# A change to a kernel

A Trainium2 kernel in Tile. Each change is traced through the code before it is run; then its result is given, and at the end why.

## The inputs

From the reference program:

~~~python
D_MODEL = 1024
BATCH = 1
SEQ = 256
DEPTH = 2
HEAD_DIM = 64
Q_BLOCK = 128
MIX_W = 256
N_BRANCH = 4
SB_HEADS = 4
NSA_HEADS = 4
NSA_GATES = 3
CMP_LEN = 32
CMP_STRIDE = 16
SEL_LEN = 64
SEL_TOPK = 16
WINDOW = 512
RET_HEADS = 4
RET_CHUNK = 128
GLA_HEADS = 4
GLA_DK = 32
GLA_DV = 64
GLA_LOWRANK = 16
GLA_TAU = 16.0
GLA_CHUNK = 64
PEER_HEADS = 8
N_KEYS = 128
N_EXPERTS = N_KEYS * N_KEYS
PEER_TOPK = 16
PEER_QDIM = 256
PEER_BLOCK = 128
DN_ALPHA = (2 * DEPTH) ** 0.25
DN_BETA = (8 * DEPTH) ** -0.25
LN_EPS = 1e-5
NEG = -1e30
IN_WIDTHS = (
    MIX_W, MIX_W, MIX_W,
    NSA_HEADS * HEAD_DIM,
    HEAD_DIM, HEAD_DIM, HEAD_DIM, HEAD_DIM, HEAD_DIM, HEAD_DIM,
    NSA_HEADS * NSA_GATES,
    MIX_W, MIX_W, MIX_W, MIX_W,
    GLA_HEADS * GLA_DK, GLA_HEADS * GLA_DK,
    GLA_HEADS * GLA_DV, GLA_HEADS * GLA_DV,
    GLA_LOWRANK,
    N_BRANCH * D_MODEL,
)
IN_TOTAL = sum(IN_WIDTHS)
kernel_name = 'hybrid_sb_nsa_ret_gla_peer_deepnorm'
def setup_inputs(seed: int = 0) -> dict:
    key = jax.random.key(seed)
    ks = jax.random.split(key, 24)
    f32 = jnp.float32
    L = DEPTH
    def nrm(k, shape, scale):
        return jax.random.normal(k, shape, f32) * scale
    return {
        'x': nrm(ks[0], (BATCH, SEQ, D_MODEL), 1.0),
        'ln_in_g': 1.0 + nrm(ks[1], (D_MODEL,), 0.02),
        'ln_in_b': nrm(ks[2], (D_MODEL,), 0.02),
        'w_in': nrm(ks[3], (L, D_MODEL, IN_TOTAL), D_MODEL ** -0.5),
        'nsa_cmp_pos': nrm(ks[4], (L, CMP_LEN, HEAD_DIM), 0.1),
        'nsa_cmp_wk': nrm(ks[5], (L, CMP_LEN * HEAD_DIM, HEAD_DIM), (CMP_LEN * HEAD_DIM) ** -0.5),
        'nsa_cmp_wv': nrm(ks[6], (L, CMP_LEN * HEAD_DIM, HEAD_DIM), (CMP_LEN * HEAD_DIM) ** -0.5),
        'ret_gn_g': 1.0 + nrm(ks[7], (L, MIX_W), 0.02),
        'ret_gn_b': nrm(ks[8], (L, MIX_W), 0.02),
        'gla_w_alpha': nrm(ks[9], (L, GLA_LOWRANK, GLA_HEADS * GLA_DK), GLA_LOWRANK ** -0.5),
        'gla_b_alpha': nrm(ks[10], (L, GLA_HEADS * GLA_DK), 0.1),
        'gla_norm_g': 1.0 + nrm(ks[11], (L, GLA_HEADS * GLA_DV), 0.02),
        'w_branch': nrm(ks[12], (L, N_BRANCH, MIX_W, D_MODEL), DN_BETA * MIX_W ** -0.5),
        'w_out': nrm(ks[13], (L, D_MODEL, D_MODEL), DN_BETA * D_MODEL ** -0.5),
        'ln1_g': 1.0 + nrm(ks[14], (L, D_MODEL), 0.02),
        'ln1_b': nrm(ks[15], (L, D_MODEL), 0.02),
        'peer_wq': nrm(ks[16], (L, D_MODEL, PEER_HEADS * PEER_QDIM), D_MODEL ** -0.5),
        'peer_keys': nrm(ks[17], (L, PEER_HEADS, 2, N_KEYS, PEER_QDIM // 2), (PEER_QDIM // 2) ** -0.5),
        'peer_u': nrm(ks[18], (L, N_EXPERTS, D_MODEL), D_MODEL ** -0.5),
        'peer_v': nrm(ks[19], (L, N_EXPERTS, D_MODEL), DN_BETA * PEER_HEADS ** -0.5),
        'ln2_g': 1.0 + nrm(ks[20], (L, D_MODEL), 0.02),
        'ln2_b': nrm(ks[21], (L, D_MODEL), 0.02),
    }
def setup_inputs(seed=0):
    import zlib
    import numpy as np
    out = dict(_drawn_inputs(seed))
    spreads = {}
    factors = {'nsa_cmp_pos': 5.289,
     'ret_gn_g': 25.381,
     'ret_gn_b': 25.373,
     'gla_w_alpha': 4.853,
     'gla_b_alpha': 8.0,
     'gla_norm_g': 24.595,
     'nsa_cmp_wk': 3.246}
    for name, (base, spread) in spreads.items():
        noise = np.random.default_rng([zlib.crc32(name.encode()), seed]).standard_normal(out[name].shape)
        drawn = base * np.exp(spread * noise) if base else spread * noise
        out[name] = jnp.asarray(drawn.astype(out[name].dtype))
    for name, factor in factors.items():
        out[name] = (out[name] * factor).astype(out[name].dtype)
    return out
~~~

## The kernel

This version passes the check below. Parts that the changes do not touch are left out, as marked.

~~~python
import math
from contextlib import ExitStack, nullcontext
import numpy as np
import concourse.bass as bass
import concourse.tile as tile
from concourse import mybir
from concourse._compat import with_exitstack
F32 = mybir.dt.float32
F32R = mybir.dt.float32r
F16 = mybir.dt.float16
I32 = mybir.dt.int32
U32 = mybir.dt.uint32
AF = mybir.ActivationFunctionType
ALU = mybir.AluOpType
AX = mybir.AxisListType
PSUM = bass.MemoryType.PSUM
P = 128
S = 256
D = 1024
ND = D // P
DEPTH = 2
ALPHA = (2 * DEPTH) ** 0.25
EPS = 1e-5
NEG = -1e30
NB = 128
RUNS = [16, 8, 5, 4, 3, 2, 2, 2] + [1] * 8
NCAND = sum(RUNS)
N_T = 18
PIECES = (((0, 512), (512, 1024)), ((0, 512), (512, 768), (768, 1024)))
GSCALE = 2.0 ** 15
TG = 64
TD = S - TG
NP = P // 2
AHEAD = 6
_parts = [
    ("glat", 9 * 128), ("ones", 128),
    ("sbmask", 128), ("sbbias", 128), ("negtri", 128), ("negones", 128),
    ("nd", 256), ("cmpb", 2 * 4 * 15), ("anyc", 2), ("sel", 128),
    ("ret", 4 * 256),
]
GROUPS = {"a": ("glat", "ones"), "b": ("sbmask", "sbbias", "negtri", "negones"),
          "c": ("nd", "cmpb", "anyc", "sel"), "d": ("ret",)}
COFF = {}
_o = 0
# ... lines 45 to 47 left out
CWID = _o
def make_consts():
    c = np.zeros((P, CWID), np.float64)
    def put(name, a):
        o, w = COFF[name]
        c[: a.shape[0], o:o + w] = a.reshape(a.shape[0], w)
    i = np.arange(P)
    s_, t_ = i[:, None], i[None, :]
    strict = (s_ < t_).astype(np.float64)
    put("sbmask", strict)
    put("sbbias", np.where(strict > 0, 0.0, NEG))
    put("negtri", -(s_ >= t_).astype(np.float64))
    put("negones", -np.ones((P, P)))
    ret = np.zeros((P, 4, 256))
    for h in range(4):
        lg = math.log1p(-(2.0 ** (-5.0 - h)))
        dg = np.where(t_ >= s_, np.exp(lg * np.maximum(t_ - s_, 0)), 0.0) * 0.125
        ret[:, h, :128] = dg
        ret[:, h, 128:] = np.exp(lg * (t_ + 128 - s_)) * 0.125
    put("ret", ret)
    glat = np.zeros((P, 9, P))
    for j in range(7):
        m = 1 << j
        ref = (t_ // (2 * m)) * 2 * m + m - 1
        upper = (t_ // m) % 2 == 1
        glat[:, j] = np.where(upper, (s_ > ref) & (s_ <= t_), (s_ > t_) & (s_ <= ref)) / 16.0
    glat[:, 7] = (s_ > t_) / 16.0
    glat[:, 8] = (s_ <= t_) / 16.0
    put("glat", glat)
    cmpb = np.zeros((P, 2, 4, 15))
    for h in range(4):
        sl = 2.0 ** (-8.0 * (h + 1) / 4)
        for tb in range(2):
            dc = (i[:, None] + 128 * tb) - (np.arange(15)[None, :] * 16 + 31)
            cmpb[:, tb, h] = np.where(dc >= 0, -sl * dc, NEG)
    ts_ = np.arange(256)[None, :] - (i[:, None] + 128)
    put("nd", np.where(ts_ <= 0, ts_, 1e2 * NEG))
    put("cmpb", cmpb)
    put("anyc", np.stack([(i >= 31), np.ones(P)], axis=1).astype(np.float64))
    sel = np.zeros((15, 128))
    for h in range(4):
        for k in range(15):
            sel[k, h * 32 + k] = 1.0
    put("sel", sel)
    put("ones", np.ones((P, 128)))
    masks = np.zeros((P, 7, 64), np.int32)
# ... lines 94 to 97 left out
    iota = np.tile(np.arange(128, dtype=np.float32), (P, 1))
    small = np.concatenate([np.eye(P, dtype=np.float32), iota], axis=1)
    return c.astype(np.float32), masks.reshape(P, 7 * 64), small
def lay_out(x, ln_in_g, ln_in_b, w_in, nsa_cmp_pos, nsa_cmp_wk, nsa_cmp_wv, ret_gn_g, ret_gn_b,
            gla_w_alpha, gla_b_alpha, gla_norm_g, w_branch, w_out, ln1_g, ln1_b,
            peer_wq, peer_keys, peer_u, peer_v, ln2_g, ln2_b):
    A = lambda v: np.ascontiguousarray(np.asarray(v))
    w_in = A(w_in)
    L = w_in.shape[0]
    r = lambda a, n: list(range(a, a + n))
    cols = []
    cols += r(2572, 128) + r(2444, 128)
# ... lines 110 to 139 left out
def trunk(ctx: ExitStack, tc: tile.TileContext, a: dict, out: bass.AP):
    nc = tc.nc
    L = a["wt"].shape[0]
    mm = nc.tensor.matmul
# ... lines 144 to 147 left out
    root = ctx.enter_context(tc.tile_pool(name="root", bufs=1))
    stream = ctx.enter_context(tc.tile_pool(name="stream", bufs=3))
    psr = ctx.enter_context(tc.tile_pool(name="psr", bufs=2, space=PSUM))
    psa = ctx.enter_context(tc.tile_pool(name="psa", bufs=2, space=PSUM))
    psb = [None]
    nx = [None, None]
    def open_nx(l):
        nx[1] = ExitStack()
        nx[0] = nx[1].enter_context(tc.tile_pool(name=f"nx{l}", bufs=1, side="right", reuse_waits="tile"))
    tiny = ctx.enter_context(tc.tile_pool(name="tiny", bufs=2))
    small = root.tile([P, 256], F32, name="small")
    identr = small[:, 0:128]
    iota = small[:, 128:256]
    onec = root.tile([P, 1], F32, name="onec")
    nc.vector.memset(onec, 1.0)
    mhalf = root.tile([P, 8], F32, name="mhalf")
    nc.vector.memset(mhalf, -0.5)
    row_ = root.tile([P, 1], F32, name="row_")
    x_sb = root.tile([P, 2, D], F32, name="x_sb")
    dram = ctx.enter_context(tc.tile_pool(name="dram", bufs=1, space=bass.MemoryType.DRAM))
    xh = root.tile([P, ND, S], F32R, name="xh")
    xl = root.tile([P, ND, S], F32R, name="xl")
    def bank(name):
        return psr.tile([P, 512], F32, tag="rot", name=name)
    def abank(name):
        return psa.tile([P, 512], F32, tag="att", name=name)
    def two(name):
        return psb[0].tile([P, 2, 512], F32, tag="two", name=name)
    def split(raw, hi, lo, pool=False):
        act(hi, raw, AF.Copy)
        if pool:
            nc.gpsimd.tensor_tensor(lo, raw, hi.bitcast(F32), op=ALU.subtract)
        else:
            last_lo[0] = tt(lo, raw, hi.bitcast(F32), op=ALU.subtract)
    last_lo, last_mm, ln_end = [None], [None], [None]
    def unit(src, shape=(P, D), pool=False, where=None, raws=None):
        raw = (raws or stream).tile(list(shape), F32, tag="raw", name="raw")
        nc.sync.dma_start(raw, src)
        hi = (where or stream).tile(list(shape), F32R, tag="hi", name="hi")
        lo = (where or stream).tile(list(shape), F32R, tag="lo", name="lo")
        split(raw, hi, lo, pool)
        return hi, lo
    def ahead(src, w, pool=False, ks_=range(4)):
        return [unit(src[k2], (P, 2, w), pool and k2 > 1, nx[0] if k2 == 3 else None) for k2 in ks_]
    def rows(us, o, w, ks_=(0, 1, 2, 3), tbs=(0, 1)):
        for tb in tbs:
            sl = slice(tb * P, (tb + 1) * P)
            for k2, (hi, lo) in zip(ks_, us):
                for j in range(2):
                    k = 2 * k2 + j
                    mm(o[:, tb, :w], xh[:, k, sl], hi[:, j, :], start=k == 0, stop=False)
                    mm(o[:, tb, :w], xh[:, k, sl], lo[:, j, :], start=False, stop=False)
                    last_mm[0] = mm(o[:, tb, :w], xl[:, k, sl], hi[:, j, :], start=False, stop=k == ND - 1)
    def three(o, ah, al, bh, bl, start, stop):
        mm(o, ah, bh, start=start, stop=False)
        mm(o, ah, bl, start=False, stop=False)
        return mm(o, al, bh, start=False, stop=stop)
    def tblock(src, o, pool=False, fresh=False):
        hi, lo = unit(src, (P, ND, P), pool)
        if fresh:
            for n, (w, x_) in enumerate(((hi, xh), (lo, xh), (hi, xl))):
                for k in range(ND):
                    last_mm[0] = mm(o, w[:, k, :], x_[:, k, :], start=n == 0 and k == 0, stop=n == 2 and k == ND - 1)
            return
        for k in range(ND):
            last_mm[0] = three(o, hi[:, k, :], lo[:, k, :], xh[:, k, :], xl[:, k, :], k == 0, k == ND - 1)
    def rsqrt_eps(var, shape, tag):
        v = tiny.tile(shape, F32, tag=tag + "v", name=tag + "v")
        nc.gpsimd.tensor_scalar(v, var, EPS, None, op0=ALU.add)
        nc.gpsimd.tensor_tensor(v, v, mhalf[:, :shape[1]], op=ALU.pow)
        return v
    def layer_norm(get, src, g_src, b_src, pool, last=None):
        g = pool.tile([P, D], F32, tag="lng", name="lng", bufs=1)
        b = pool.tile([P, D], F32, tag="lnb", name="lnb", bufs=1)
        for t_, s_ in ((g, g_src), (b, b_src)):
            nc.sync.dma_start(t_, bass.AP(tensor=s_.tensor, offset=s_.offset, ap=[[0, P], [1, D]]))
        def block(tb):
            st = tiny.tile([P, 4, 6], F32, tag="lnst", name="lnst")
            with tc.issue_after(ln_end[0].ins) if tb else nullcontext():
                for c0, c1 in PIECES[tb]:
                    r = get(tb, c0, c1)
                    for q in range(c0 // 256, c1 // 256):
                        nc.vector.bn_stats(st[:, q, :], r[:, 256 * q - c0:256 * q + 256 - c0])
            mv = tiny.tile([P, 2], F32, tag="lnmv", name="lnmv")
            nc.vector.bn_aggr(mv, st)
            rs = rsqrt_eps(mv[:, 1:2], [P, 1], "ln")
            for k in range(2):
                c = slice(k * 512, k * 512 + 512)
                xt = x_sb[:, tb, c]
                stt(xt, src[:, tb, c], mv[:, 0:1], g[:, c], op0=ALU.subtract, op1=ALU.mult)
                ln_end[0] = stt(xt, xt, rs, b[:, c], op0=ALU.mult, op1=ALU.add)
                if last is not None:
                    nc.sync.dma_start(last[tb * P:(tb + 1) * P, c], xt)
            def turn():
                with tc.issue_after(last_mm[0].ins) if last_mm[0] else nullcontext():
                    for k in range(2):
                        pt = abank("pt")
                        for i in range(4):
                            nc.tensor.transpose(pt[:, i * P:(i + 1) * P], x_sb[:, tb, (4 * k + i) * P:(4 * k + i + 1) * P], identr)
                        ptv = pt.rearrange("p (k t) -> p k t", k=4)
                        h_ = xh[:, 4 * k:4 * k + 4, tb * P:(tb + 1) * P]
                        l_ = xl[:, 4 * k:4 * k + 4, tb * P:(tb + 1) * P]
                        act(h_, ptv, AF.Copy)
                        tt(l_, ptv, h_.bitcast(F32), op=ALU.subtract)
            return turn
        return block
    def residual(y):
        def get(tb, c0, c1):
            xt = x_sb[:, tb, c0:c1]
            stt(xt, xt, ALPHA, y[tb][c0 // 512][:, c0 % 512:c0 % 512 + c1 - c0], op0=ALU.mult, op1=ALU.add)
            return xt
        return get, x_sb
    def natural(y, parts, first, last, tbs=(0, 1), at=None):
        for tb in tbs:
            sl = slice(tb * P, (tb + 1) * P)
            head = [(n, c0, c0 + 512) for n in range(len(parts) - 2 if last and tb == 0 else 0) for c0 in (0, 512)]
            for n, c0, c1 in head + [(n, *c) for c in PIECES[tb if last else 0] for n in range(len(head) // 2, len(parts))]:
                ah, al, hi, lo = parts[n]
                o = y[tb][c0 // 512][:, c0 % 512:c0 % 512 + c1 - c0]
                begin = first and n == 0 and c0 % 512 == 0
                mm(o, ah[:, sl], hi[:, c0:c1], start=begin, stop=False, skip_group_check=True)
                mm(o, ah[:, sl], lo[:, c0:c1], start=False, stop=False, skip_group_check=True)
                last_mm[0] = mm(o, al[:, sl], hi[:, c0:c1], start=False, stop=last and n == len(parts) - 1, skip_group_check=True)
                if at and at[0] == (c0, n):
                    at[1]()
    def accumulators(es, name):
        py = es.enter_context(tc.tile_pool(name=name, bufs=1, space=PSUM, reuse_waits="tile"))
        return [[py.tile([P, 512], F32, name=f"y{tb}{h}") for h in range(2)] for tb in range(2)]
    def mixing(l, us, turn):
        with ExitStack() as es:
            mg = es.enter_context(tc.tile_pool(name=f"mg{l}", bufs=1, side="right"))
            mix = mg.tile([P, ND, S], F32, name="mix")
            mh = mg.tile([P, ND, S], F32R, name="mh")
            ml = mg.tile([P, ND, S], F32R, name="ml")
            eb = es.enter_context(ExitStack())
            psb[0] = eb.enter_context(tc.tile_pool(name=f"psb{l}", bufs=2, space=PSUM, reuse_waits="tile"))
            at = eb.enter_context(tc.tile_pool(name=f"at{l}", bufs=1, reuse_waits="tile"))
            tmp = eb.enter_context(tc.tile_pool(name=f"tmp{l}", bufs=1, reuse_waits="tile"))
            late = eb.enter_context(tc.tile_pool(name=f"late{l}", bufs=1, reuse_waits="tile"))
            last_exp = [None]
            tc.keep_in_program_order(nc.scalar.preload_act_table_set("natural_log_exp_and_others"))
            def proj(b0, dst, scale=1.0):
                n = dst.shape[1] if len(dst.shape) == 3 else 1
                o = []
                def step(j):
                    if j == 0:
                        o.append(bank("o_t"))
                    tblock(a["wt"][l, b0 + j], o[0][:, j * S:(j + 1) * S])
                    if j == n - 1:
                        act(dst, o[0][:, :n * S].rearrange("p (j t) -> p j t", j=n) if n > 1 else o[0][:, :S], AF.Copy, scale=scale)
                return [lambda j=j: step(j) for j in range(n)]
            def new(name, n=2):
                return at.tile([P, n, S] if n > 1 else [P, S], F32, name=name)
            v1 = at.tile([P, 2, 512], F32, name="v1")
            v2 = at.tile([P, 2, 412], F32, name="v2")
            def interleave(dense, thin, rate):
                due = 0.0
                for d in dense:
                    d()
                    due += rate
                    with tc.issue_after(last_mm[0].ins):
                        while due >= 1 and next(thin, 0) != 0:
                            due -= 1
                with tc.issue_after(last_mm[0].ins):
                    for _ in thin:
                        pass
            def silu(raw):
                sg = tmp.tile([P, 2, S], F32, tag="sg", name="sg")
                with tc.issue_after(last_exp[0].ins):
                    act(sg, raw, AF.Sigmoid)
                nc.gpsimd.tensor_tensor(raw, raw, sg, op=ALU.mult)
            oT = {}
            def out_split(n, src):
                hi = late.tile([P, 2, S], F32R, tag="oh", name="oh", bufs=3)
                lo = late.tile([P, 2, S], F32R, tag="ol", name="ol", bufs=3)
                split(src, hi, lo)
                oT[n] = (hi, lo)
            gates, ends = {}, {}
            def gate_steps(n, func=AF.Sigmoid):
                gates[n] = late.tile([P, ND, S], F32, tag="gates", name="gates", bufs=2)
                o = []
                def step(j):
                    if j % 2 == 0:
                        o.append(bank("o_m"))
                    tblock(a["wt"][l, N_T + 8 * n + j], o[-1][:, (j % 2) * S:(j % 2 + 1) * S])
                    if j % 2:
                        with tc.issue_after(last_exp[0].ins) if func is AF.Sigmoid else nullcontext():
                            act(gates[n][:, j - 1:j + 1, :], o[-1].rearrange("p (j t) -> p j t", j=2), func)
                return [lambda j=j: step(j) for j in range(ND)]
            first = []
            wo_us = []
            def merge(n):
                us = [unit(a["wbr"][l, n, c]) for c in range(2)]
                if n == 2:
                    wo_us.append(unit(a["wout"][l, 0]))
                oh, ol = oT[n]
                per = 2 if n == 2 else 4
                for d0 in range(0, ND, per):
                    if n == 2:
                        o = (bank, abank)[d0 // 2 % 2]("o_p")
                    else:
                        o = two("o_p").rearrange("p r c -> p (r c)")
                    for i in range(per):
# ... lines 351 to 361 left out
                    tt(g_, ov, g_, op=ALU.mult)
                    (nc.gpsimd.tensor_tensor if n != 2 else tt)(m_, m_, g_, op=ALU.add)
                    if n == 2:
                        split(m_, mh[:, sl, :], ml[:, sl, :])
                first.append(n)
            def stick_breaking():
                ob = abank("ob")
                obv = ob.rearrange("p (j t) -> p j t", j=2)
                for hb in range(2):
# ... lines 371 to 377 left out
                    e = tmp.tile([P, 2, 384], F32, tag="sbe", name="sbe")
# ... lines 379 to 381 left out
                    sp = tmp.tile([P, 2, 384], F32, tag="sbsp", name="sbsp")
# ... lines 383 to 404 left out
            def nsa():
                blk = []
                for src, nm in ((kc0, "bk"), (vc0, "bv")):
                    b_ = at.tile([P, 16, 15], F32, name=nm)
                    sv = src.rearrange("p (b i j) -> p b i j", b=16, i=8)
                    for j in range(2):
                        rows = slice(64 * j, 64 * j + 64)
# ... lines 412 to 419 left out
                kcT = at.tile([P, 15], F32, name="kcT")
# ... lines 421 to 427 left out
                vc = at.tile([15, 64], F32, name="vc")
                act(vc, cv[:15, :64], AF.Copy)
                cr = abank("cr")
                mm(cr[:, :64], C("sel")[:15, :], vc, start=True, stop=True)
                vbd = at.tile([P, 2, P], F32, name="vbd")
                nc.vector.memset(vbd, 0.0)
# ... lines 434 to 437 left out
                E, O = ce[:, 0, :], ce[:, 1, :]
                pc = at.tile([P, 2, 4, 32], F32, name="pc")
# ... lines 440 to 453 left out
                mx = tiny.tile([P, 8], F32, tag="cmx", name="cmx")
# ... lines 455 to 457 left out
                sm = tiny.tile([P, 8], F32, tag="csm", name="csm")
# ... lines 459 to 468 left out
                pcT = at.tile([P, S], F32, name="pcT")
# ... lines 470 to 477 left out
                for br, kT in enumerate((ks, kw)):
                    pT = tmp.tile([P, 2, 4, S], F32, tag="w8", name="npT")
                    for tb in range(2):
                        w_ = (tb + 1) * P
                        sc = tmp.tile([P, 4, w_], F32, tag=f"w{2 * tb + 2}", name="nsc")
# ... lines 483 to 491 left out
                        mx = tiny.tile([P, 4], F32, tag="nmx", name="nmx")
                        nc.vector.tensor_reduce(mx, sc, axis=AX.X, op=ALU.max, negate=True)
                        sm = tiny.tile([P, 4], F32, tag="nsm", name="nsm")
# ... lines 495 to 511 left out
            def finish(n, og, sil_t, gi, bi):
# ... lines 513 to 516 left out
                y = tmp.tile([P, 2, S], F32, tag="fy", name="fy")
                ptv = pt.rearrange("p (c t) -> p c t", c=2)
                for c in range(2):
                    if bi is not None:
                        ts(y[:, c], ptv[:, c], chan[:, gi, c:c + 1], chan[:, bi, c:c + 1], op0=ALU.mult, op1=ALU.add)
                    else:
# ... lines 523 to 525 left out
            def retention():
# ... lines 527 to 529 left out
                for hb in range(2):
# ... lines 531 to 536 left out
                    w = tmp.tile([P, 2, 384], F32, tag="sbe", name="rw")
# ... lines 538 to 547 left out
                og = tmp.tile([P, 2, 4, 64], F32, tag="og", name="og")
                act(og, ov, AF.Copy)
                ogv = og.rearrange("p b h d -> p (b h) d")
                st = tiny.tile([P, 8, 6], F32, tag="rst", name="rst")
                mv = tiny.tile([P, 8, 2], F32, tag="rmv", name="rmv")
# ... lines 553 to 559 left out
            def gla():
# ... lines 561 to 565 left out
                e = tmp.tile([P, S], F32, tag="gae", name="gae")
# ... lines 567 to 569 left out
                ls = at.tile([P, 2, P], F32, name="ls")
                stt(ls.rearrange("p b k -> p (b k)"), x0[:, :S], 0.0, e, op0=ALU.min, op1=ALU.subtract)
                yield
                T = C("glat").rearrange("p (j t) -> p j t", j=9)
                qkf = [late.tile([P, 2, 8, P], F32, tag="gates", name=nm, bufs=2) for nm in ("qf", "kf")]
                qf, kf = ([t_[:, tb] for tb in range(2)] for t_ in qkf)
                for tb in range(2):
                    sl = slice(tb * P, (tb + 1) * P)
                    f = tmp.tile([P, 8, P], F32, tag="w4", name="gf")
# ... lines 579 to 587 left out
                atts = [at.tile([P, 4, P], F32, name=f"att{tb}") for tb in range(2)]
                atto = at.tile([P, 4, P], F32, name="atto")
                def upper(ap, j):
                    return ap.rearrange("p (g u r) -> p g u r", u=2, r=1 << j)[:, :, 1, :]
                def level(big, c0, tb, hs, j):
                    m = 1 << j
                    for hi_, h in enumerate(hs):
                        rows = slice(32 * h, 32 * h + 32)
                        mm(big[:, hi_, c0:c0 + 64].rearrange("p (g r) -> p g r", r=m), kf[tb][rows, j, :], upper(qf[tb][rows, j, :], j),
                           start=True, stop=True, tile_position=(32 * h, 0))
                def place(big, c0, tb, hs, j):
                    m = 1 << j
                    for hi_, h in enumerate(hs):
                        nc.vector.copy_predicated(upper(atts[tb][:, h, :], j), masks[:, j, :].rearrange("p (g r) -> p g r", r=m),
                                                  big[:, hi_, c0:c0 + 64].rearrange("p (g r) -> p g r", r=m))
# ... lines 603 to 638 left out
                sq = tmp.tile([P, 8, 64], F32, tag="w2", name="gsq")
                act(sq, o.rearrange("p (g d) -> p g d", g=8), AF.Square)
                ms = tiny.tile([P, 8], F32, tag="gms", name="gms")
# ... lines 642 to 644 left out
                og = tmp.tile([P, 2, 4, 64], F32, tag="og", name="og2")
# ... lines 646 to 657 left out
            def load_consts(k):
                o = COFF[GROUPS[k][0]][0]
                w = sum(COFF[n][1] for n in GROUPS[k])
                t_ = at.tile([P, w], F32, name="cs" + k)
                nc.sync.dma_start(t_, a["consts"][:, o:o + w])
                for n in GROUPS[k]:
                    cst[n] = t_[:, COFF[n][0] - o:COFF[n][0] - o + COFF[n][1]]
            C = lambda n: cst[n]
            ident = identr
            load_consts("a")
            wal = at.tile([16, P], F32, name="wal")
            nc.sync.dma_start(wal, a["walpha"][l])
            bal = at.tile([1, P], F32, name="bal")
            nc.sync.dma_start(bal, a["balpha"][l])
            masks = at.tile([P, 7, 64], I32, name="masks")
            nc.sync.dma_start(masks, a["masks"].rearrange("p (j t) -> p j t", j=7))
            chan = at.tile([P, 3, 2], F32, name="chan")
            nc.sync.dma_start(chan, a["chan"][l])
            lrT = at.tile([16, S], F32, name="lrT")
# ... lines 677 to 680 left out
            ng = at.tile([P, 2, 12], F32, name="ng")
# ... lines 682 to 688 left out
            pos = at.tile([P, 16], F32, name="pos")
            o1 = []
            def wide(k2):
                if k2 == 0:
                    o1.append(two("o_n"))
                rows([unit(a["wn1"][l, k2], (P, 2, 512))], o1[0], 512, (k2,))
                if k2 == 3:
                    act(v1, o1[0], AF.Copy)
            def halves():
                for t_, src, r0 in ((kc0, kv, 0), (vc0, kv, 64), (ks, kk, 0), (kw, kk, 64)):
                    for q in (0, 64):
                        nc.sync.dma_start(t_[q:q + 64, :], src[r0:r0 + 64, :])
                load_consts("d")
                for nm, tag in (("wk", "w8"), ("wv", "w4")):
                    wkv.append(tmp.tile([P, 16, 64], F32, tag=tag, name=nm))
                    nc.sync.dma_start(wkv[-1], a[nm][l])
            def loads():
                load_consts("b")
                load_consts("c")
                nc.sync.dma_start(pos, a["pos"][l])
            def both(f, g):
                return lambda: (f(), g())
# ... lines 711 to 716 left out
            def thin():
                for f in (gla, stick_breaking, nsa, retention):
                    yield from f()
                    if f is gla:
                        dense_3.extend(gate_steps(3, AF.Copy))
            dense_3 = []
            def all_dense():
                yield from dense
                assert dense_3
                yield from dense_3
            interleave(all_dense(), thin(), 1.25)
            silu(silg)
            silu(silr)
            with tc.issue_after(last_exp[0].ins):
                act(gates[3], gates[3], AF.Sigmoid)
            with tc.issue_after(last_mm[0].ins):
                ends[3]()
            run = lambda fs: [f() for f in fs]
# ... lines 735 to 739 left out
            run(g2[:4])
            with tc.issue_after(last_mm[0].ins):
                ends[2]()
            merge(1)
# ... lines 744 to 746 left out
            mg2 = es.enter_context(tc.tile_pool(name=f"mg2{l}", bufs=1, reuse_waits="tile"))
            y = accumulators(es, f"pyo{l}")
            wo = es.enter_context(tc.tile_pool(name=f"wo{l}", bufs=ND - 1, reuse_waits="tile"))
            wr = es.enter_context(tc.tile_pool(name=f"wr{l}", bufs=4, reuse_waits="tile"))
            ln = layer_norm(*residual(y), a["ln1_g"][l], a["ln1_b"][l], mg2)
            us = wo_us + [unit(a["wout"][l, k], pool=k % 2 == 1, where=wo, raws=wr) for k in range(1, ND)]
            parts = [(mh[:, k, :], ml[:, k, :], *us[k]) for k in range(ND)]
            us = ahead(a["wq0"][l], 512)
# ... lines 755 to 757 left out
    def experts(l, us, turn, last):
        with ExitStack() as es:
            ep = es.enter_context(tc.tile_pool(name=f"ep{l}", bufs=1, reuse_waits="tile"))
            eb = es.enter_context(ExitStack())
            i1T = ep.tile([P, S], F16, name="i1T")
            i2T = ep.tile([P, S], F16, name="i2T")
            gT = ep.tile([P, 2, S], F16, name="gT")
            ghi = ep.tile([P, S], F32, name="ghi")
            idx = ep.tile([P, NP], U32, name="idx")
            idxa = ep.tile([P, NP], U32, name="idxa")
            gate = ep.tile([P, NP], F32, name="gate")
            looked = dram.tile([P, NB, TG], F32, name=f"looked{l}")
            Q = NB // 4
            def expert_act(e2, B, pool):
                o = bank("o_u")
                for i in range(2):
                    tblock(a["u"][l, 2 * e2 + i], o[:, i * S:(i + 1) * S], pool and i == 1)
                ov = o.rearrange("p (j t) -> p j t", j=2)
                act(B[:, 2 * e2:2 * e2 + 2, :], ov[:, :, :TD], AF.Gelu)
                keep(e2, ov)
            def keep(e2, ov):
                if e2 % 2 == 0:
                    kept[0] = ep.tile([P, 4, TG], F32, tag="kept", name="kept", bufs=3)
                act(kept[0][:, 2 * (e2 % 2):2 * (e2 % 2) + 2, :], ov[:, :, TD:], AF.Gelu)
                if e2 % 2:
                    nc.scalar.dma_start(looked[:, 2 * e2 - 2:2 * e2 + 2, :], kept[0])
            kept = [None]
            with ExitStack() as es2:
                kp = es2.enter_context(tc.tile_pool(name=f"kp{l}", bufs=1, reuse_waits="tile"))
                tv = kp.tile([P, 2, 8, 2, 16], F32, name="tv")
                ti = kp.tile([P, 2, 8, 2, 16], U32, name="ti")
                steps = []
                def advance(budget):
                    with tc.issue_after(last_lo[0].ins):
                        while steps and budget > 0:
                            cost, f = steps.pop(0)
                            budget -= cost
                            f()
                def top16(v_, i_, s_, n, tag):
                    def first():
                        nc.vector.max(v_[:, 0:8], s_)
                        nc.vector.max_index(i_[:, 0:8], v_[:, 0:8], s_)
                    def second():
                        s2 = kp.tile([P, n], F32, tag=tag, name=tag, bufs=2)
                        nc.vector.match_replace(s2, v_[:, 0:8], s_, -3e38)
                        nc.vector.max(v_[:, 8:16], s2)
                        nc.vector.max_index(i_[:, 8:16], v_[:, 8:16], s2)
                    return [(0.4 if n > 64 else 0.25, first), (0.6 if n > 64 else 0.35, second)]
                psx = es2.enter_context(tc.tile_pool(name=f"psx{l}", bufs=1, space=PSUM, reuse_waits="tile"))
                o0 = psx.tile([P, 2, 512], F32, name="o_q0")
                later = []
                qs, kts = {}, {}
                def turn_q(tb):
                    pt = psx.tile([P, 512], F32, name=f"qt{tb}")
                    for j in range(4):
                        nc.tensor.transpose(pt[:, j * P:(j + 1) * P], qn[:, tb, j * P:(j + 1) * P], identr)
                    act(qs[0][:, tb], pt.rearrange("p (j t) -> p j t", j=4), AF.Copy)
                def scores(g):
                    for tb in range(2):
                        s_ = abank("s")
                        for j in range(4):
                            q = qs[0][:, tb, j, :] if g == 0 else qs[g][j // 2][:, j % 2, tb * P:(tb + 1) * P]
                            mm(s_[:, j * P:(j + 1) * P], q, kts[g][:, j, :], start=True, stop=True)
                        sc = kp.tile([P, 4, P], F32, tag="sc", name="sc", bufs=8)
                        act(sc, s_.rearrange("p (j n) -> p j n", j=4), AF.Copy)
                        for j in range(4):
                            h, p_ = (4 * g + j) // 2, j % 2
                            steps.extend(top16(tv[:, tb, h, p_, :], ti[:, tb, h, p_, :], sc[:, j, :], P, "s2"))
# ... lines 826 to 829 left out
                qn = kp.tile([P, 2, 512], F32, name="qn")
                qs[0] = kp.tile([P, 2, 4, P], F32, name="q0")
# ... lines 832 to 834 left out
                for g in range(4):
                    kts[g] = kp.tile([P, 4, P], F32, tag="kt", name="kt", bufs=3)
                    nc.sync.dma_start(kts[g], a["keys"][l, :, 4 * g:4 * g + 4, :])
                    qs.setdefault(g, [])
                    for jp in range(2 if g else 0):
                        o = bank("o_q")
                        for i in range(2):
                            tblock(a["wq"][l, 4 * (g - 1) + 2 * jp + i], o[:, i * S:(i + 1) * S], i == 1)
                            if later:
                                with tc.issue_after(last_mm[0].ins):
                                    later.pop(0)()
                            advance(1.3)
                        q = kp.tile([P, 2, S], F32, tag="q", name="q", bufs=3)
                        act(q, o.rearrange("p (j t) -> p j t", j=2), AF.Copy)
                        qs[g].append(q)
                    if g:
                        later.append(lambda g=g: scores(g))
                    else:
                        nx[1].close()
                bp0 = eb.enter_context(tc.tile_pool(name=f"bp{l}", bufs=1, side="right", reuse_waits="tile"))
                B0 = bp0.tile([P, NB // 2, TD], F32, name="B0")
                rest = []
                tf = kp.tile([P, 2, 8, 2, 16], F32, name="tf")
                tfv = tf.rearrange("p b h s k -> p (b h) s k")
                tvv = tv.rearrange("p b h s k -> p (b h) s k")
                df = kp.tile([P, 16, 2, 16], F32, name="df")
                cv = kp.tile([P, 16, NCAND], F32, name="cv")
                bv = kp.tile([P, 16, 16], F32, name="bv")
                bp = kp.tile([P, 16, 16], U32, name="bp")
                mx = kp.tile([P, 16], F32, name="mx")
                full = lambda n: kp.tile([P, 16, 16], F32, name=n)
                pos, rank, f1, f2 = full("bpf"), full("rank"), full("f1"), full("f2")
                def prep():
                    nc.vector.tensor_copy(tf, ti)
                    tt(df[:, :, :, 1:16], tfv[:, :, :, 1:16], tfv[:, :, :, 0:15], op=ALU.subtract)
                def cand(dst, src, o, a0, na, nb_):
                    return lambda: tt(dst[:, :, o:o + na * nb_].rearrange("p g (i j) -> p g i j", i=na),
                                      src[:, :, 0, a0:a0 + na, None].to_broadcast([P, 16, na, nb_]),
                                      src[:, :, 1, None, 0:nb_].to_broadcast([P, 16, na, nb_]), op=ALU.add)
                rest.append((0.8, prep))
                o = 0
# ... lines 876 to 880 left out
                def softmax():
                    nc.vector.tensor_copy(mx, bv[:, :, 0])
                    tt(bv, bv, mx[:, :, None].to_broadcast([P, 16, 16]), op=ALU.subtract)
                    act(bv, bv, AF.Exp)
                    nc.vector.tensor_reduce(mx, bv, axis=AX.X, op=ALU.add)
                    nc.vector.reciprocal(mx, mx)
                    tt(bv, bv, mx[:, :, None].to_broadcast([P, 16, 16]), op=ALU.mult)
                def begin():
                    nc.vector.tensor_copy(pos, bp)
                    nc.vector.tensor_copy(f1, tfv[:, :, 0, 0:1].to_broadcast([P, 16, 16]))
                    nc.vector.tensor_copy(f2, tfv[:, :, 1, 0:1].to_broadcast([P, 16, 16]))
                    nc.vector.tensor_copy(rank, pos)
                def walk(src, acc, at_, diff):
                    def f():
                        d = kp.tile([P, 16, 16], F32, tag="walk", name="walk", bufs=4)
                        stt(d, src, float(at_), diff, op0=ALU.is_ge, op1=ALU.mult)
                        tt(acc, acc, d, op=ALU.add)
                    return f
                def run_of(at_, n):
                    def f():
                        d = kp.tile([P, 16, 16], F32, tag="walk", name="walkr", bufs=4)
                        ts(d, pos, float(at_), float(n), op0=ALU.is_ge, op1=ALU.mult)
                        tt(rank, rank, d, op=ALU.subtract)
                    return f
                def index():
                    g32 = kp.tile([P, S], F32, name="g32")
                    for src, dst in ((f1, i1T), (f2, i2T), (bv, g32)):
                        pt = abank("pt2")
                        for tb in range(2):
                            nc.tensor.transpose(pt[:, tb * P:(tb + 1) * P], src[:, 8 * tb:8 * tb + 8, :].rearrange("p h k -> p (h k)"), identr)
                        act(dst, pt[:, :S], AF.Copy, scale=GSCALE if src is bv else 1.0)
                    flat = lambda v: v[:, 8:16, :].rearrange("p h k -> p (h k)")
                    ef = kp.tile([P, P], F32, name="ef")
                    ei = kp.tile([P, 2, P], U32, name="ei")
# ... lines 915 to 939 left out
                e2 = 0
                while steps or later or rest:
                    if not later:
                        steps += rest
                        rest = []
                    expert_act(e2, B0, e2 % 2 == 0)
                    if later:
                        with tc.issue_after(last_mm[0].ins):
                            later.pop(0)()
                    advance(2.1)
# ... lines 950 to 955 left out
            ep2 = es.enter_context(tc.tile_pool(name=f"ep2{l}", bufs=1, reuse_waits="tile"))
            B1 = ep2.tile([P, NB // 2, TD], F32, name="B1")
            place = ep2.tile([P, 3 * TG], F32, name="place")
# ... lines 959 to 961 left out
            def fetch(n):
                t_ = ep2.tile([P, D], F32, tag="row", name="row", bufs=AHEAD)
                nc.gpsimd.indirect_dma_start(t_, None, a["v"], bass.IndirectOffsetOnAxis(ap=idx[:, n:n + 1], axis=0))
                rows_.append(t_)
            for n in range(AHEAD):
                fetch(n)
            H = NB // 2
            def masks_of(t8, sp):
                t0 = 8 * t8
                pairs = lambda v: v[:, t0:t0 + 8].rearrange("p (g t) -> p g t", t=2)[:, :, None, :].to_broadcast([P, 4, P, 2])
                m2 = sp.tile([P, 4, P, 2], F16, tag="m2", name="m2", bufs=2)
                me = sp.tile([P, 4, P, 2], F16, tag="me", name="me")
                mlo = sp.tile([P, 4, P, 2], F16, tag="mlo", name="mlo", bufs=2)
                mhi = sp.tile([P, 8, P], F16, tag="mhi", name="mhi", bufs=2)
                tt(me, iota2[:, None].to_broadcast([P, 4, P, 2]), pairs(i1T), op=ALU.is_equal)
                for t in range(8):
                    act(mhi[:, t, :], me[:, t // 2, :, t % 2], AF.Copy, scale=ghi[:, t0 + t:t0 + t + 1])
                tt(mlo, me, pairs(gT[:, 1, :]), op=ALU.mult)
                tt(m2, iota2[:, None].to_broadcast([P, 4, P, 2]), pairs(i2T), op=ALU.is_equal)
                return m2, mhi, mlo
            def spread(t8, ms, ready, pg):
                t0 = 8 * t8
                m2, mhi, mlo = ms
                o = pg.tile([P, 8, P], F32, tag="o_g", name="o_g")
                for t in range(8):
                    w = m2[:, t // 2, :, t % 2]
                    mm(o[:, t, :], w, mhi[:, t, :], start=True, stop=False)
                    last_mm[0] = mm(o[:, t, :], w, mlo[:, t // 2, :, t % 2], start=False, stop=True)
                ov = o.rearrange("p t i -> p i t")
                for B, c0, n in ((B0, 0, H), (B1, H, ready)):
# ... lines 992 to 996 left out
            with ExitStack() as es3:
                iota2 = ep2.tile([P, P, 2], F16, name="iota2")
                nc.vector.tensor_copy(iota2, iota[:, :, None].to_broadcast([P, P, 2]))
                sp = es3.enter_context(tc.tile_pool(name=f"sp{l}", bufs=1, reuse_waits="tile"))
                pg = es3.enter_context(tc.tile_pool(name=f"pg{l}", bufs=2, space=PSUM, reuse_waits="tile"))
                done, NT = 0, TD // 8
                ms = masks_of(0, sp)
                for e2 in range(Q):
# ... lines 1005 to 1010 left out
                    if n:
                        act(ov[:, :, :n], ov[:, :, :n], AF.Gelu)
                        tt(bs[:, :, :n], ov[:, :, :n], bs[:, :, :n], op=ALU.mult)
                    if n < TD:
                        act(bs[:, :, n:], ov[:, :, n:TD], AF.Gelu)
                    keep(Q + e2, ov)
                    upto = min(NT, -(-((e2 + 1) * NT) // (Q - 2)))
                    while done < upto:
                        spread(done, ms, 2 * e2 + 2, pg)
                        done += 1
                        ms = masks_of(done, sp) if done < NT else None
            y = accumulators(es, f"pye{l}")
            y0, yp = y
            gp = es.enter_context(tc.tile_pool(name=f"gp{l}", bufs=1, reuse_waits="tile"))
            acc = gp.tile([P, D], F32, name="acc")
            def lookup(g):
                w = gp.tile([P, 8], F32, tag="w", name="w", bufs=4)
                for n in range(8):
                    i_ = idxa[:, 8 * g + n:8 * g + n + 1]
                    nc.gpsimd.indirect_dma_start(w[:, n:n + 1], None, looked.rearrange("p b t -> (p b t)")[:, None],
                                                 bass.IndirectOffsetOnAxis(ap=i_, axis=0))
                ws.append(w)
            def use(n):
                t_, w = rows_[n], ws[n // 8]
                if n % 8 == 0:
                    tt(w, w, gate[:, n:n + 8], op=ALU.mult)
                if n == 0:
                    ts(acc, t_, w[:, 0:1], None, op0=ALU.mult)
                else:
                    stt(acc, t_, w[:, n % 8:n % 8 + 1], acc, op0=ALU.mult, op1=ALU.add)
            def pairs(upto):
                while used[0] < min(upto, NP):
                    n = used[0]
                    with tc.issue_after(last_lo[0].ins):
                        use(n)
                    used[0] += 1
                    if n + AHEAD < NP:
                        fetch(n + AHEAD)
                    if n % 8 == 4 and n // 8 + 2 < NP // 8:
                        lookup(n // 8 + 2)
            ws, used = [], [0]
            lookup(0)
            lookup(1)
            def acts(e2, pool):
                aw = pool.tile([P, 2, TD, 2], F32R, tag="aw", name="aw", bufs=3)
                split((B0, B1)[e2 // Q][:, 2 * (e2 % Q):2 * (e2 % Q) + 2, :], aw[:, :, :, 0], aw[:, :, :, 1])
                return aw
            def first_rows(c0, c1, b_, part, begin, end):
                aw, i, hi, lo = part
                o = y0[c0 // 512][:, c0 % 512:c0 % 512 + c1 - c0]
                mm(o, aw[:, i, :P, 0], hi[:, c0:c1], start=begin, stop=False, skip_group_check=True)
                mm(o, aw[:, i, :P, 1], hi[:, c0:c1], start=False, stop=False, skip_group_check=True)
                last_mm[0] = mm(o, aw[:, i, :P, 0], lo[:, c0:c1], start=False, stop=end, skip_group_check=True)
            def other_rows(c0, c1, b_, part, begin, end):
                aw, i, hi, lo = part
                o = yp[c0 // 512][:, c0 % 512:c0 % 512 + c1 - c0]
                w = aw[:, i, P:, :].rearrange("p t r -> p (t r)")
                mm(o, w, hi[:, c0:c1], start=begin, stop=False, skip_group_check=True)
                last_mm[0] = mm(o, w, lo[:, c0:c1], start=False, stop=end, skip_group_check=True)
            def parts_of(e2, pool, where):
                aw = acts(e2, pool)
                return [(aw, i, *unit(vd[2 * e2 + i], where=where)) for i in range(2)]
            def outputs(e2, pool, where):
                for i, p_ in enumerate(parts_of(e2, pool, where)):
                    for f in (first_rows, other_rows):
                        for c0 in (0, 512):
                            f(c0, c0 + 512, 2 * e2 + i, p_, e2 == 0 and i == 0, False)
            def ending(e2s, pool):
                parts = [p_ for e2 in e2s for p_ in parts_of(e2, pool, pool)]
                n_ = len(parts)
                order = [(n, c0) for n in range(n_ - 2) for c0 in (0, 512)] + [(n, c0) for c0 in (0, 512) for n in (n_ - 2, n_ - 1)]
                for n, c0 in order:
                    first_rows(c0, c0 + 512, 0, parts[n], False, n == n_ - 1)
                turn = ln(0)
                ys = pool.tile([P, D], F32, name="ys", bufs=1)
                for c0 in (0, 512):
                    for n in range(n_):
                        other_rows(c0, c0 + 512, 0, parts[n], False, n == n_ - 1)
                    for q in range(c0, c0 + 512, 256):
                        (act(ys[:, q:q + 256], yp[c0 // 512][:, q - c0:q - c0 + 256], AF.Copy) if q == c0 else
                         nc.vector.tensor_copy(ys[:, q:q + 256], yp[c0 // 512][:, q - c0:q - c0 + 256]))
                y[1] = [bank("y1") for h in range(2)]
                for src, sel in ((acc, place[:, :P]), (ys, place[:, TG:TG + P])):
                    for h in range(2):
                        last_mm[0] = mm(y[1][h], sel, src[:, 512 * h:512 * h + 512], start=src is acc, stop=src is ys)
                if last is None:
                    turn()
                return ln(1)
            vd = a["v"].rearrange("(b p) d -> b p d", p=P)[l * NB:(l + 1) * NB]
            es5 = es.enter_context(ExitStack())
            vp = es5.enter_context(tc.tile_pool(name=f"vp{l}", bufs=2))
            for e2 in range(Q):
                outputs(e2, vp, None)
                pairs(e2 - 2)
            es5.close()
            eb.close()
            if last is None:
                open_nx(l + 1)
            vq = es.enter_context(tc.tile_pool(name=f"vq{l}", bufs=4, side="right", reuse_waits="tile"))
            for e2 in range(Q, 2 * Q - 2):
                outputs(e2, vq, vq)
                pairs(Q - 3 + -(-(e2 - Q + 1) * 5 // 4))
            ln = layer_norm(*residual(y), a["ln2_g"][l], a["ln2_b"][l], vq, last)
            us = None if last is not None else ahead(a["wn2"][l + 1], 412)
            assert used[0] == NP
            return us, ending([2 * Q - 2, 2 * Q - 1], vq)
    with ExitStack() as es0:
        p0 = es0.enter_context(tc.tile_pool(name="p0", bufs=1))
        xin = p0.tile([P, 2, D], F32, name="xin")
# ... lines 1120 to 1123 left out
        each = p0.tile([P, P], F32, name="each")
# ... lines 1125 to 1131 left out
        us += ahead(a["wn2"][0], 412, True, (1, 2, 3))
        with tc.issue_after(ln_end[0].ins):
            turn = ln0(1)
    for l in range(L):
        us, turn = experts(l, *mixing(l, us, turn), out if l == L - 1 else None)
def kernel(**inputs):
    import concourse.bacc as _bacc
# ... lines 1139 to 1141 left out
    for name, v in lay_out(**inputs).items():
        arrays[f"in_{name}_dram"] = v
        args[name] = nc.dram_tensor(f"in_{name}_dram", v.shape, mybir.dt.from_np(v.dtype), kind="ExternalInput").ap()
    out = nc.dram_tensor("out_0_dram", (S, D), F32, kind="ExternalOutput").ap()
    with tile.TileContext(nc) as tc:
        trunk(tc, args, out)
    r = _run(nc, [arrays], core_ids=[0])
    return r.results[0]["out_0_dram"].reshape(1, S, D)
~~~

## The check

Each version is built for the chip and then run in the instruction-level simulator with its race detector on. The run must end, and the outputs must be finite and agree with the reference within bounds. A version can fail by a data race, a semaphore race, a deadlock, NaN or inf, wrong values, a read of memory that it has not written, or a refusal by the build. The simulator fills memory that was never written with NaN and refuses most reads of bytes that still belong to an earlier tile. Tile gives a tile its slot at its first write; tiles of one tag take their slots in the order in which the code first writes them, while other ready work may be reordered; a deadlock over slots is found when the kernel is built.

## Change 1, to the kernel above

~~~diff
--- before.py
+++ after.py
@@ -31,7 +31,7 @@
 TG = 64
 TD = S - TG
 NP = P // 2
-AHEAD = 6
+AHEAD = 4
 _parts = [
     ("glat", 9 * 128), ("ones", 128),
     ("sbmask", 128), ("sbbias", 128), ("negtri", 128), ("negones", 128),
@@ -181,7 +181,7 @@
             last_lo[0] = tt(lo, raw, hi.bitcast(F32), op=ALU.subtract)
     last_lo, last_mm, ln_end = [None], [None], [None]
     def unit(src, shape=(P, D), pool=False, where=None, raws=None):
-        raw = (raws or stream).tile(list(shape), F32, tag="raw", name="raw")
+        raw = (raws or stream).tile(list(shape), F32, tag="raw", name="raw", bufs=3)
         nc.sync.dma_start(raw, src)
         hi = (where or stream).tile(list(shape), F32R, tag="hi", name="hi")
         lo = (where or stream).tile(list(shape), F32R, tag="lo", name="lo")
@@ -1052,7 +1052,7 @@
             lookup(0)
             lookup(1)
             def acts(e2, pool):
-                aw = pool.tile([P, 2, TD, 2], F32R, tag="aw", name="aw", bufs=3)
+                aw = pool.tile([P, 2, TD, 2], F32R, tag="aw", name="aw", bufs=2 if pool is vp else 3)
                 split((B0, B1)[e2 // Q][:, 2 * (e2 % Q):2 * (e2 % Q) + 2, :], aw[:, :, :, 0], aw[:, :, :, 1])
                 return aw
             def first_rows(c0, c1, b_, part, begin, end):
@@ -1069,7 +1069,7 @@
                 last_mm[0] = mm(o, w, lo[:, c0:c1], start=False, stop=end, skip_group_check=True)
             def parts_of(e2, pool, where):
                 aw = acts(e2, pool)
-                return [(aw, i, *unit(vd[2 * e2 + i], where=where)) for i in range(2)]
+                return [(aw, i, *unit(vd[2 * e2 + i], where=(None, where)[i], raws=(None, pool)[i])) for i in range(2)]
             def outputs(e2, pool, where):
                 for i, p_ in enumerate(parts_of(e2, pool, where)):
                     for f in (first_rows, other_rows):
@@ -1092,24 +1092,25 @@
                 y[1] = [bank("y1") for h in range(2)]
                 for src, sel in ((acc, place[:, :P]), (ys, place[:, TG:TG + P])):
                     for h in range(2):
-                        last_mm[0] = mm(y[1][h], sel, src[:, 512 * h:512 * h + 512], start=src is acc, stop=src is ys)
+                        with tc.issue_after(last_mm[0].ins):
+                            last_mm[0] = mm(y[1][h], sel, src[:, 512 * h:512 * h + 512], start=src is acc, stop=src is ys)
                 if last is None:
                     turn()
                 return ln(1)
             vd = a["v"].rearrange("(b p) d -> b p d", p=P)[l * NB:(l + 1) * NB]
             es5 = es.enter_context(ExitStack())
-            vp = es5.enter_context(tc.tile_pool(name=f"vp{l}", bufs=2))
+            vp = es5.enter_context(tc.tile_pool(name=f"vp{l}", bufs=3))
             for e2 in range(Q):
                 outputs(e2, vp, None)
-                pairs(e2 - 2)
+                pairs(e2 - 4)
             es5.close()
             eb.close()
             if last is None:
                 open_nx(l + 1)
-            vq = es.enter_context(tc.tile_pool(name=f"vq{l}", bufs=4, side="right", reuse_waits="tile"))
+            vq = es.enter_context(tc.tile_pool(name=f"vq{l}", bufs=2, side="right", reuse_waits="tile"))
             for e2 in range(Q, 2 * Q - 2):
                 outputs(e2, vq, vq)
-                pairs(Q - 3 + -(-(e2 - Q + 1) * 5 // 4))
+                pairs(Q - 5 + -(-(e2 - Q + 1) * 5 // 4))
             ln = layer_norm(*residual(y), a["ln2_g"][l], a["ln2_b"][l], vq, last)
             us = None if last is not None else ahead(a["wn2"][l + 1], 412)
             assert used[0] == NP
~~~

### Trace

1. The hunks, in the diff's order:
 - `AHEAD` goes from 6 to 4. It sets the slots of tag `row` in `ep2` and the distance of `fetch`.
 - `raw` in `unit` gets `bufs=3`, in whichever pool holds it.
 - `aw` has 2 slots in `vp` and 3 in `vq`.
 - `parts_of` gives part i=0 `where=None, raws=None`, so everything is in `stream`. Part i=1 gets `where=where, raws=pool`.
 - The selection matmuls into `y[1]` get `issue_after(last_mm[0].ins)`.
 - The `vp` default is 3 slots, and the `vq` default drops from 4 to 2.
 - `pairs` is called with `e2 - 4`, and with `Q - 5 + ...`.

2. `AHEAD`. The first loop does `fetch(0)` to `fetch(3)` in 4 slots. `use(0)` reads `rows_[0]`, then `fetch(4)` takes slot 0, whose last reader `use(0)` is already in the code. In the middle, `use(30)` precedes `fetch(34)`, which takes slot 2. At the end, n=59 fetches 63 and n=60 fetches nothing, since 64 < 64 is false. `rows_[n]` always exists before `use(n)`.

3. Does `pairs` still reach 64? Q = 32 and NP = 64. At e2=0 the bound is -4, so nothing runs. At e2=31 it is 27. In the second loop e2=32 gives 27+2=29. At e2=46, ceil(75/4)=19 gives 46. At e2=60, ceil(145/4)=37 gives 64. At e2=61, 27+38=65 is cut to 64. `assert used[0] == NP` holds.
 Lookups: groups 0 and 1 come first, and n=4 issues group 2 before n=16 needs it. The last is n=44, issuing group 7. Tag `w` keeps 4 slots and three groups are live at most.

4. `pool is vp`: `vp` is a local of `experts`, assigned before the first `outputs` call, and the closure sees it. In `vp`, `aw` has 2 slots. The third `aw` waits for the matmuls of two trips back, which are earlier in the code and need nothing later. That closes.

5. Space during the first value loop, per partition, in bytes.
 - Root: small 1024, `x_sb`, `xh` and `xl` 3 × 8192, small tiles about 96, together 25696.
 - `stream`: 3 tags × 3 × 4096 = 36864. `tiny`: about 1280.
 - `ep`: 512+512+1024+1024+3×256+3072 = 6912. B0 and B1: 2 × 49152 = 98304.
 - `ep2`: place 768, iota2 512, row 4 × 4096, together 17664.
 - `gp`: 4096 + 128 = 4224.
 - `vp`: raw 3 × 4096 + aw 2 × 3072 = 18432.
 
 The sum is 209376. The Trainium skill's SBUF page gives 224 KiB less 16 KiB of scratch, about 208 KiB, so about 3,500 remain. The earlier figure was 1024 less: `vp` grows by 9216 while `row` shrinks by 8192. A few lines near `place` are left out, so the sum may not be complete, but no overflow is shown.
 
 `vq` before: hi and lo 8 × 4096, aw 9216, ys, lng and lnb 12288, giving 54272. After: 16384 + 12288 + 9216 + 12288 = 50176. It shrinks.

6. Slots in the first loop, `where=None`. Both parts take hi and lo in `stream` as before. Each trip uses two of three slots, and each is freed by matmuls of its own part. Part 1's raw is in `vp` with 3 slots and is freed by its split. No later instruction is needed.

7. Slots in the second loop, e2 = 32 to 61. Part 0 takes one hi and one lo of `stream`. Part 1 takes one each in `vq`, which has 2 slots. At e2=34 the third `vq` hi takes the slot of e2=32, freed by that trip's `first_rows` and `other_rows`. This loop runs through.

8. The ending for l=0, where `last` is None. The code order is:
 `us = None if last is not None else ahead(a["wn2"][l + 1], 412)`
 and only then
 `return us, ending([2 * Q - 2, 2 * Q - 1], vq)`.
 `ahead` makes four units. Its `where` is `nx[0] if k2 == 3 else None`, so k2 = 0, 1 and 2 put hi and lo in `stream`. `stream` was opened with `bufs=3`, so tags `hi` and `lo` are then fully held by these three units.
 
 Next `ending` runs `parts_of(62, vq, vq)`. Part 0 now has `(None, where)[0]`, hence a `stream` hi and lo: the fourth of each tag after the three from `ahead`. Who frees the first of those? The only readers of a weight unit from `ahead` are the matmuls that take it with `xh` and `xl`, the form printed in `rows`; `us` is returned to `mixing(l + 1, us, turn)`. The exact line there is left out, but the tiles are handed to the next layer and `experts` reads them nowhere.

9. Can those readers run before the ending? They belong to layer 1 and need the new `xh`. That is written in `turn()` from `x_sb`, which `ln(0)` and `ln(1)` write after `residual` reads `y[0]` and `y[1]`. `y0` is finished by `first_rows(..., parts[n], False, n == n_ - 1)` for n = 0 to 3, and `parts[0]` reads the very hi and lo that wait for a slot. The cycle is:
 - the split of e2=62 part 0 waits for the slot of `us[0]`;
 - that slot waits for layer 1's matmuls;
 - they wait for `xh` from `turn`;
 - `turn` waits for `ln(0)`;
 - `ln(0)` waits for `y0`;
 - `y0` waits for `parts[0]`.

10. Could reordering let the ending's tiles take the slots first? Tiles of one tag are first written in code order, and `ahead` comes first in the code. The three `ahead` hi tiles depend only on weights and on slots that the second loop frees, so they do take all three. Different shapes do not help, since one tag shares its slots. In the code before the change, `where=pool` put all four ending hi and lo pairs in `vq` with 4 slots; only `raw` came from `stream`, and it is freed by its own split. That exit is now removed for parts 0 and 2. `ending` would need two `stream` slots of each tag and none can be freed.

11. The selection matmuls. The added edge puts each after the previous matmul, all on TensorE and already in that code order. `acc` is complete after `pairs`, and `ys` is copied from `yp` after `other_rows`. No edge points forward, and the two `y1` banks of `rot` are not affected.

12. Weighing: the slot cycle in steps 8 to 10 is certain on every schedule and is met when the build allots slots for layer 0's ending. The space figure leaves about 3,500 bytes apart from hidden lines and is only a remote alternative. The row, pair and `aw` changes close. The forecast is a deadlock over the `hi` and `lo` slots of `stream`, found when the kernel is built.

Verdict before the run: it deadlocks (chance of passing: 3 in 100).

### Result

The version deadlocked.

~~~text
DeadlockException: Deadlock detected!
Tile hi_11834 (needed by I-11836, InstActivation from kernel.py::177) is waiting for a slot of tag 'hi' (without tag= or offset=, a tile's tag is its name) of pool 'stream' (bufs=3); all of that tag's slots are held by hi_11807, hi_11813, hi_11819.
Tile raw_12082 (needed by I-12083, InstDMACopy from kernel.py::185) is waiting for a slot of tag 'raw' (without tag= or offset=, a tile's tag is its name) of pool 'stream' (bufs=3); all of that tag's slots are held by raw_11832, raw_11847, raw_12050.
If the tiles on a line above must be live at the same time, raise bufs= for their tag or give some of them another tag.
  line 1147, in kernel: with tile.TileContext(nc) as tc:
~~~

## Trying a fix

Steps 8 to 10 found this. `hi_11834` is part 0 of e2=62; `hi_11807`, `hi_11813` and `hi_11819` are k2 = 0 to 2 of `ahead`. The `raw` line follows from blocked splits. Tracing `ending` before `ahead` cures it without `vq`'s two extra slot pairs, 16384 bytes.

~~~diff
--- before.py
+++ after.py
@@ -1113,7 +1113,8 @@
                 pairs(Q - 5 + -(-(e2 - Q + 1) * 5 // 4))
             ln = layer_norm(*residual(y), a["ln2_g"][l], a["ln2_b"][l], vq, last)
+            assert used[0] == NP
+            turn = ending([2 * Q - 2, 2 * Q - 1], vq)
             us = None if last is not None else ahead(a["wn2"][l + 1], 412)
-            assert used[0] == NP
-            return us, ending([2 * Q - 2, 2 * Q - 1], vq)
+            return us, turn
     with ExitStack() as es0:
         p0 = es0.enter_context(tc.tile_pool(name="p0", bufs=1))
~~~

The ending now holds two of three `stream` slots per tag, and its other two pairs fill `vq`. All are freed by `first_rows` and `other_rows`, which no longer wait for layer 1. The units of `ahead` take slots afterwards, and no pool grows. `ahead` now follows `turn()` and `ln(1)`, but needs only weights and slots released by earlier code. A later fault hidden in layer 1 or left-out lines remains possible; a pass is likely. Chance of passing: 88 in 100.

The patched version passed the check.

The run confirms that the slot cycle is gone and that no second fault hid behind it in the simulator; the patched version was not run on a chip. The patch cures the fault for the check and keeps every hunk of the change. Two of the `ahead` units bound for `stream` now wait for the ending's slots. More slots in `vq` would not help alone, because `(None, where)[0]` still sends part 0 to `stream`; all four of the ending's pairs would have to go to `vq`, as they did before the change with four slots per tag.

## Why change 1 failed

The rule comes from the code and the message: a tag's slots go to its tiles in code order, so a tile that waits behind a prefetch must not be one that the prefetch's own readers need. Before the change `where=pool` with four `vq` slots kept the ending's `hi` and `lo` out of `stream`, so the order of `ahead` and `ending` did not matter.

On a chip. The build stops while the instructions are being ordered, so no program exists and nothing reaches a chip.

The trace in hindsight. Steps 8 to 10 decided it, and they hold. The counts of `pairs` (27, 29, 46, 64, 65), the sum 209376 with about 3,500 left, and the `vq` totals 54272 and 50176 all recount.

Step 5 leans on unseen lines near `place`, as it says. The failing build stopped while ordering instructions; the patched version, whose pools are the same size, passed. Step 9 leans on an unseen consumer in `mixing`; the three held tiles bear it out. The trace did not follow `raw`, the message's second line.

To carry over. When a change moves tiles to a tag that other code shares, list the tiles of that tag that earlier code leaves live across the phase, as a prefetch for the next layer does. Check whether their readers depend on the moved tiles, and whether the tag has slots left for as many of the moved tiles as must be live at once. If the readers depend on them and too few slots are left, write the phase before the prefetch, give its tiles slots in a pool that the prefetch does not use, or give the tag enough slots for both.
